# A change to a kernel

A Trainium2 kernel in Tile. Each change is traced through the code before it is run; then its result is given, and at the end why.

## The inputs

From the reference program:

~~~python
D_MODEL = 1024
BATCH = 1
SEQ = 512
DEPTH = 1
ATT_PATTERNS = ((128, 1), (512, 4), (2048, 16))
ATT_GROUPS = len(ATT_PATTERNS)
ATT_HEADS = 8
ATT_HEAD_DIM = 64
ATT_WIDTH = ATT_HEADS * ATT_HEAD_DIM
ATT_BLOCK = 128
RWKV_WIDTH = D_MODEL
RWKV_HEAD_DIM = 64
RWKV_HEADS = RWKV_WIDTH // RWKV_HEAD_DIM
DECAY_LORA = 64
AAA_LORA = 64
GATE_LORA = 160
D_FF = 2816
CONV_WIDTH = 3
N_BRANCHES = 2
ATT_IN = ATT_GROUPS * 3 * ATT_WIDTH
RWKV_IN = 3 * RWKV_WIDTH + DECAY_LORA + AAA_LORA + GATE_LORA
GATE_IN = N_BRANCHES * D_MODEL
N_IN = ATT_IN + RWKV_IN + GATE_IN
RMS_EPS = 1e-6
GN_EPS = 64e-5
kernel_name = 'hybrid_dilated_attn_rwkv7_convffn_adaln'
_drawn_inputs = setup_inputs
def setup_inputs(seed: int = 0) -> dict:
    key = jax.random.key(seed)
    ks = iter(jax.random.split(key, 32))
    f32 = jnp.float32
    L, D, C = DEPTH, D_MODEL, RWKV_WIDTH
    def nrm(shape, scale):
        return jax.random.normal(next(ks), shape, f32) * scale
    ramp = (jnp.arange(C, dtype=f32) / (C - 1)) ** 0.85
    inputs = {}
    inputs['x'] = nrm((BATCH, SEQ, D), 1.0)
    inputs['c'] = nrm((BATCH, D), 1.0)
    inputs['w_ada'] = nrm((L, D, 6 * D), 0.3 * D ** -0.5)
    inputs['b_ada'] = nrm((L, 6 * D), 0.02)
    inputs['norm1_w'] = 1.0 + nrm((L, D), 0.05)
    inputs['w_in'] = nrm((L, D, N_IN), D ** -0.5)
    inputs['b_gate'] = nrm((L, GATE_IN), 0.1)
    inputs['mu_shift'] = jax.random.uniform(next(ks), (L, RWKV_IN), f32)
    inputs['w0'] = -6.5 + 5.0 * ramp + nrm((L, C), 0.1)
    inputs['w2'] = nrm((L, DECAY_LORA, C), 0.1 * DECAY_LORA ** -0.5)
    inputs['a0'] = nrm((L, C), 0.1)
    inputs['a2'] = nrm((L, AAA_LORA, C), AAA_LORA ** -0.5)
    inputs['g2'] = nrm((L, GATE_LORA, C), GATE_LORA ** -0.5)
    inputs['k_k'] = 0.85 + nrm((L, C), 0.05)
    inputs['k_a'] = 1.0 + nrm((L, C), 0.05)
    inputs['r_k'] = nrm((L, RWKV_HEADS, RWKV_HEAD_DIM), 0.1)
    inputs['lnx_w'] = 1.0 + nrm((L, C), 0.05)
    inputs['lnx_b'] = nrm((L, C), 0.02)
    inputs['w_att_out'] = nrm((L, ATT_WIDTH, D), ATT_WIDTH ** -0.5)
    inputs['w_rwkv_out'] = nrm((L, C, D), C ** -0.5)
    inputs['w_o'] = nrm((L, D, D), D ** -0.5)
    inputs['norm2_w'] = 1.0 + nrm((L, D), 0.05)
    inputs['w_up'] = nrm((L, D, 2 * D_FF), D ** -0.5)
    inputs['conv_w'] = nrm((L, CONV_WIDTH, 2 * D_FF), CONV_WIDTH ** -0.5)
    inputs['conv_b'] = nrm((L, 2 * D_FF), 0.02)
    inputs['w_down'] = nrm((L, D_FF, D), D_FF ** -0.5)
    inputs['norm_f_w'] = 1.0 + nrm((D,), 0.05)
    return inputs
def setup_inputs(seed=0):
    import zlib
    import numpy as np
    out = dict(_drawn_inputs(seed))
    spreads = {}
    factors = {'b_ada': 3.007,
     'norm1_w': 5.862,
     'b_gate': 8.0,
     'w2': 64.0,
     'a0': 8.0,
     'k_k': 200.0,
     'k_a': 7.638,
     'lnx_w': 200.0,
     'lnx_b': 200.0,
     'norm2_w': 29.544,
     'conv_b': 64.0,
     'w0': 6.216}
    for name, (base, spread) in spreads.items():
        noise = np.random.default_rng([zlib.crc32(name.encode()), seed]).standard_normal(out[name].shape)
        drawn = base * np.exp(spread * noise) if base else spread * noise
        out[name] = __import__('jax').numpy.asarray(drawn.astype(out[name].dtype))
    for name, factor in factors.items():
        out[name] = (out[name] * factor).astype(out[name].dtype)
    return out
~~~

## The kernel

This version passes the check below. Parts that the changes do not touch are left out, as marked.

~~~python
import heapq
import math
from contextlib import ExitStack
import concourse.bass as bass
import concourse.tile as tile
from concourse import mybir
from concourse._compat import with_exitstack
from concourse.masks import make_identity
F32 = mybir.dt.float32
F32R = mybir.dt.float32r
AF = mybir.ActivationFunctionType
ALU = mybir.AluOpType
AX = mybir.AxisListType
PSUM = bass.MemoryType.PSUM
DRAM = bass.MemoryType.DRAM
P = 128
S = 512
D = 1024
KD = D // P
NT = S // P
FF = 2816
NFF = FF // P
ATT_W = 512
ATT_IN = 4608
RW_IN = 3360
GATE0 = ATT_IN + RW_IN
C = 64
NCH = S // C
BIG = 1e30
RMS_EPS = 1e-6
GN_EPS = 64e-5
# ... lines 32 to 38 stand in the diff
        self.out, self.dbg = out, dbg
        for k, v in ins.items():
            setattr(self, k, v)
        self.uid = 0
        self.unit, self.small = 0, []
    def n(self, s):
        self.uid += 1
        return f"{s}_{self.uid}"
    def dump(self, name, src):
        if self.dbg and name in self.dbg:
            self.nc.sync.dma_start(self.dbg[name], src)
    def mm(self, out, lhsT, rhs, start, stop):
        return self.nc.tensor.matmul(out, lhsT, rhs, start=start, stop=stop)
    def tr(self, out, in_, start=True, stop=True):
        self.nc.tensor.matmul(
            out, in_, self.ident[: in_.shape[0], : in_.shape[0]],
            is_transpose=True, start=start, stop=stop,
        )
    def gemm(self, out, lh, rh, kt, first=True, last=True):
        for k in range(kt):
            ah, al = lh(k)
            bh, bl = rh(k)
            self.mm(out, ah, bh, first and k == 0, False)
            self.mm(out, ah, bl, False, False)
            self.mm(out, al, bh, False, last and k == kt - 1)
    def gemm_ks(self, out, lh, rh, ks, kt):
        for k in ks:
            ah, al = lh(k)
            bh, bl = rh(k)
            self.mm(out, ah, bh, k == 0, False)
            self.mm(out, ah, bl, False, False)
            ins = self.mm(out, al, bh, False, k == kt - 1)
        return ins
    def gemm_g(self, out, lh, rh, kt):
        for k in range(kt):
# ... lines 74 to 78 left out
            yield
    def later(self, units, fn):
        self.uid += 1
        heapq.heappush(self.small, (self.unit + units, self.uid, fn))
# ... lines 83 to 85 left out
    def stream(self, items):
        nxt = next(items)
        w = nxt[1]()
        while nxt:
            level, _, body = nxt
            while level > self.level:
                yield False
            cw, nxt = w, next(items, None)
            w = nxt[1]() if nxt else None
            for _ in body(cw):
# ... lines 96 to 98 left out
                yield True
# ... lines 100 to 112 left out
        raw = (pool or self.wp).tile([P, size], F32, name=self.n("raw"), **(dict(tag="raw", bufs=2) | kw))
# ... lines 114 to 116 left out
    def split_w(self, raw, lo_eng=None, pool=None, tag="w", **kw):
# ... lines 118 to 120 left out
        for x in ("hi", "lo"):
            t = (pool or self.wp).tile([P, size], F32R, tag=tag + x, name=self.n(tag + x), **kw)
            hl.append(t[:, : kt * n].rearrange("p (k f) -> p k f", k=kt))
# ... lines 124 to 126 left out
    def wcol(self, src, kt, lo_eng=None):
        return self.split_w(self.load_w(src, kt, src.shape[1]), lo_eng)
    def consts(self):
        nc, ctx, tc = self.nc, self.ctx, self.tc
        self.cp = cp = ctx.enter_context(tc.tile_pool(name="cp", bufs=1))
        self.dr = ctx.enter_context(tc.tile_pool(name="dr", bufs=1, space=DRAM))
# ... lines 133 to 163 left out
    def vec_cols(self, b, items, pr, pp, q):
        nc = self.nc
        rows = pr.tile([P, P], F32, name=f"rows{b}", tag=f"rows{b}")
# ... lines 167 to 180 left out
    def vec_rest(self, pr, pp):
        nc, cp = self.nc, self.cp
        q = nc.sync
        self.vec_cols(1, [("mu", self.mu_shift[0], 26), ("w0", self.w0[0], 8), ("a0", self.a0[0], 8),
# ... lines 185 to 187 left out
                          ("norm2_w", self.norm2_w[0], 8)], pr, pp, q)
        self.vec_cols(2, [("cw0", self.conv_w[0][0], 44), ("cw1", self.conv_w[0][1], 44)], pr, pp, q)
        self.vec_cols(3, [("cw2", self.conv_w[0][2], 44), ("conv_b", self.conv_b[0], 44)], pr, pp, q)
# ... lines 191 to 222 left out
        raw = pool.tile([P, w], F32, tag="araw", name=self.n("araw"), **kw)
# ... lines 224 to 237 left out
    def ada_rest(self, accp, psp):
        nc = self.nc
        res = {}
        for part, name in ((2, "gt1"), (3, "sh2"), (4, "sc2"), (5, "gt2")):
            acc = accp.tile([P, D], F32, tag="acc", name=self.n("acc"))
            for k in range(KD):
                self.ada_step(acc, k, part * D, accp)
                yield
            if name in ("sh2", "sc2"):
                ps = psp(name)
                res[name] = self.ada_cols(ps, acc, name, part * D)
            else:
                row = accp.tile([1, D], F32, tag="row", name=self.n("row"), bufs=1)
                nc.sync.dma_start(row, self.b_ada[:, part * D : (part + 1) * D])
                for hf in range(2):
                    ps = psp(name)
# ... lines 254 to 264 left out
    def norm_T(self, xn, n, hi, lo, g, b, pool, psp):
        nc = self.nc
        for kq in range(0, KD, 4):
            ps = psp("tr")
# ... lines 269 to 279 left out
    def start(self, ctx):
# ... lines 281 to 283 left out
        ek = self.ek = ctx.enter_context(tc.tile_pool(name="ek", bufs=1, reuse_waits="tile"))
        es = ExitStack()
        st = es.enter_context(tc.tile_pool(name="st", bufs=2, side="right", reuse_waits="tile"))
        i_es = ExitStack()
        sx = i_es.enter_context(tc.tile_pool(name="sx", bufs=2, side="right", reuse_waits="tile"))
        sp = es.enter_context(tc.tile_pool(name="stps", bufs=2, space=PSUM, reuse_waits="tile"))
        psp = lambda s: sp.tile([P, 512], F32, tag="sp", name=self.n(s))
        self.vec_cols(0, [("c", self.c[0], 8), ("b_ada", self.b_ada[0], 48), ("norm1_w", self.norm1_w[0], 8)],
                      st, psp, nc.sync)
# ... lines 293 to 296 left out
        self.raws = [ek.tile([P, 2, 512], F32, tag="raw", name=self.n("raw"), bufs=4) for _ in range(4)]
# ... lines 298 to 303 left out
        for hf in range(2):
            acc.append(ada_half(1, hf))
# ... lines 306 to 317 left out
        def scale(hf):
            sc = self.ada_cols(self.mmp("ada"), acc[hf][0], f"sc1{hf}", D + hf * 512)
# ... lines 320 to 330 left out
        def rows(k):
            if k % 2 == 0:
                w.append([self.wp.tile([P, 2, 512], F32R, tag="w" + x, name=self.n("w" + x)) for x in ("hi", "lo")])
# ... lines 334 to 343 left out
        def turn(k):
            ps = psp("tr")
            for i in range(NT):
                self.tr(ps[:, i * P : (i + 1) * P], xt[i][:, k * P : (k + 1) * P], i == 0, i == NT - 1)
            t = st.tile([P, S], F32, tag=f"xnT{k}", name=self.n("xnT"), bufs=1)
            nc.scalar.copy(t, ps)
            xnT.append(t)
# ... lines 351 to 353 left out
        for k in range(4):
            turn(k)
# ... lines 356 to 358 left out
        with tc.issue_after(first.ins):
            for k in range(4, KD):
                turn(k)
# ... lines 362 to 370 left out
        with tc.issue_after(acc[3][1].ins):
            for hf in range(2):
                b = self.ada_cols(self.mmp("ada"), acc[2 + hf][0], f"sh1{hf}", hf * 512)
# ... lines 374 to 378 left out
        i_es.close()
# ... lines 380 to 387 left out
        for part in range(2):
            self.early.append(ek.tile([P, 2, S], F32, name=f"early{part}"))
# ... lines 390 to 395 left out
        es.close()
# ... lines 397 to 414 left out
    def attention(self, tick):
# ... lines 416 to 418 left out
        with ExitStack() as es:
            ap = es.enter_context(tc.tile_pool(name="ap", bufs=1, reuse_waits="tile"))
            wk = es.enter_context(tc.tile_pool(name="awk", bufs=2, reuse_waits="tile"))
            ps = es.enter_context(tc.tile_pool(name="aps", bufs=2, space=PSUM, reuse_waits="tile"))
# ... lines 423 to 439 left out
            def proj_T(g, part, hf, perm):
                t = wk.tile([P, 2, S], F32, tag=f"qk{part}{g}", name=self.n("qk"), bufs=1)
                for i in range(2):
                    tick()
                    hi, lo = self.wcol(self.w_in[0][:, g * 1536 + part * 512 + hf * 256 + i * P :][:, :P], KD)
                    pm = self.mmp("qk")
                    self.gemm(pm, lambda k: (hi[:, k, :], lo[:, k, :]), self.hT, KD)
                    dst, src = t[:, i, :], pm[:, :]
# ... lines 448 to 455 left out
            def proj_V(hf):
# ... lines 457 to 465 left out
                for b in range(0, 4, 2):
                    if hf:
                        tick()
                    pm = self.mmp("v")
                    for q in range(2):
                        tok = slice((b + q) * P, (b + q + 1) * P)
                        for k in range(KD):
                            for x, (a, w) in enumerate(((self.hhi, hi), (self.hlo, hi), (self.hhi, lo))):
                                self.mm(pm[:, q * 256 : q * 256 + 256], a[:, k, tok], w[:, k, :],
                                        q == 0 and k == 0 and x == 0, q == 1 and k == KD - 1 and x == 2)
                    nc.scalar.copy(t[:, b : b + 2, :], pm.rearrange("p (b f) -> p b f", b=2))
                return t
            def proj_V12(hf):
                t = wk.tile([P, 4, 512], F32, tag="v12", name=self.n("v12"), bufs=1)
                hi = [self.ek.tile([P, 2, 512], F32R, tag="raw", name=self.n("wvhi"), bufs=4) for _ in range(4)]
# ... lines 481 to 492 left out
                for b in range(4):
                    tick()
                    pm = self.mmp("v")
                    tok = slice(b, S, 4)
                    for k in range(KD):
                        wh, wl = hi[k // 2][:, k % 2, :], lo[k // 2][:, k % 2, :]
                        self.mm(pm, self.hhi[:, k, tok], wh, k == 0, False)
                        self.mm(pm, self.hlo[:, k, tok], wh, False, False)
                        self.mm(pm, self.hhi[:, k, tok], wl, False, k == KD - 1)
                    nc.scalar.copy(t[:, b, :], pm)
                return t
            def attend(gi, hf, blocks, mask, V, order=[(n, (0, 1)) for n in range(4)]):
                for n, tiles in order:
                    po = ps.tile([P, 256], F32, tag="po", name=self.n("po"))
                    for i in tiles:
                        pt = ps.tile([P, 2, 256], F32, tag="pt", name=self.n("pt"))
                        width = None
                        for h in range(2):
# ... lines 511 to 521 left out
                            pr = wk.tile([P, 256], F32, tag="pr", name=self.n("pr"))
                            nc.scalar.activation(pr[:, :width], sm[:, :width], AF.Exp, bias=mx, scale=-1.0,
                                                 accum_out=stt[gi][:, n, 1, hd : hd + 1])
                            for j in range(0, width, P):
                                self.tr(pt[:, h, j : j + P], pr[:, j : j + P],
# ... lines 527 to 559 left out
                return [hd(self.ek.tile([P, 2, S], F32R, tag="raw", name=n + str(y), bufs=4)) for y in range(3)]
            qkv = []
            for hf in range(2):
# ... lines 563 to 565 left out
                qkv.append((q, k, proj_V(hf)))
            self.start_rest(ps.tile([P, 256], F32, tag="po", name=self.n("bias")))
            for hf in (1, 0):
# ... lines 569 to 572 left out
                def blk0(i, h, rows, n):
# ... lines 574 to 576 left out
                    ks = slice(lo, lo + 256)
                    return [(qp[h][:, n * P : (n + 1) * P], x[h][:, ks], 0) for x in (kh, kl)], 256 - w, w
# ... lines 579 to 582 left out
            o.append(ap.tile([P, 4, ATT_W], F32, tag="o1", name="o1"))
# ... lines 584 to 601 left out
            for gi in range(2):
# ... lines 603 to 615 left out
                al.append(ea)
# ... lines 617 to 628 left out
        self.dump("att", self.att_d)
# ... lines 630 to 637 left out
    def rwkv(self, tail):
        nc, tc = self.nc, self.tc
        es = self.rw_ctx = ExitStack()
        rp = self.rp = es.enter_context(tc.tile_pool(name="rp", bufs=1, reuse_waits="tile"))
        self.cw = es.enter_context(tc.tile_pool(name="cw", bufs=2, reuse_waits="tile"))
        gpool = lambda es, g: es.enter_context(tc.tile_pool(name=f"gp{g}", bufs=4, reuse_waits="tile"))
        gp1 = gpool(es, 1)
        self.cps = es.enter_context(tc.tile_pool(name="cps", bufs=1, space=PSUM, reuse_waits="tile"))
        self.y_d = self.dr.tile([P, KD, S], F32, name="y_d")
# ... lines 647 to 652 left out
        self.ip = es.enter_context(tc.tile_pool(name="ip", bufs=1, reuse_waits="tile"))
        even = ExitStack()
# ... lines 655 to 659 left out
        pre = ExitStack()
        self.pp = rp = pre.enter_context(tc.tile_pool(name="pp", bufs=1, reuse_waits="tile"))
        self.pps = pre.enter_context(tc.tile_pool(name="pps", bufs=1, space=PSUM, reuse_waits="tile"))
        self.shbuf = [rp.tile([P, S + 1], F32, name=f"sh{i}") for i in range(2)]
        self.shi = 0
        for t in self.shbuf:
            nc.vector.memset(t[:, 0:1], 0.0)
        self.one0 = rp.tile([P, NCH, C + 1], F32, name="one0")
        nc.gpsimd.memset(self.one0, 1.0)
        nc.gpsimd.memset(self.one0[:, :, 0:1], 0.0)
        self.l2l = rp.tile([P, 2, P], F32R, name="l2l")
        nc.vector.tensor_scalar(self.l2l, self.ident.unsqueeze(1).to_broadcast([P, 2, P]), 0.0, 0.0,
                                op0=ALU.mult, op1=ALU.add)
        self.prs = [[{}, {}] for _ in range(4)]
        self.invs, self.gd, self.level = {}, [], 0
        gates = iter(range(KD, 2 * KD))
        def items():
            yield from self.lora()
            yield from self.pair(0, 0)
            yield from self.pair(0, 1)
            yield from self.pair(1, 0)
            yield from self.pair(1, 1)
            for _ in range(7):
                yield self.early_gate(next(gates))
            for lv, g in ((1, 2), (2, 3)):
                for i in range(2):
                    for _, w, body in self.pair(g, i):
                        yield lv, w, body
# ... lines 688 to 693 stand in the diff
            for g in range(2):
                self.steps(fill, self.back(g), self.chain(g))
                self.level += 1
            self.go(fill, 10 ** 6)
            assert not self.small
            pre.close()
            more = tail()
            self.level += 1
            self.steps(fill, self.back(2), self.chain(2))
            even.close()
            more()
            self.level += 1
            self.steps(fill, self.back(3), self.chain(3))
            self.go(fill, 10 ** 6)
            self.flush()
    def psx(self, s):
        return self.pps.tile([P, 512], F32, tag="px", name=self.n(s), bufs=2)
    def rcol(self, c0, n):
        return self.wcol(self.w_in[0][:, c0 : c0 + n], KD, lo_eng=self.nc.vector)
    def lora(self):
        nc = self.nc
        base = ATT_IN + 3 * D
        pp = self.pp
        def rates(w):
            pm = self.mmp("lw")
            yield from self.gemm_g(pm, lambda k: (w[0][:, k, :], w[1][:, k, :]), self.hT, KD)
            t = pp.tile([P, S], F32, tag="k", name=self.n("lt"), bufs=2)
            self.shift(pm, self.col["mu"][:, 24:25], self.omu[:, 24:25], t)
            nc.scalar.activation(t[:64, :], t[:64, :], AF.Tanh)
            nc.scalar.copy(self.lw[:64, :], t[:64, :])
            nc.scalar.copy(self.la[64:, :], t[64:, :])
# ... lines 725 to 731 stand in the diff
            self.shift(pm, mu, omu, t, rows=n)
            nc.scalar.activation(t, t, AF.Tanh, scale=0.5)
            nc.vector.tensor_scalar(t, t, 0.5, 0.5, op0=ALU.mult, op1=ALU.add)
            if n == P:
                self.split(t, self.sg0h, self.sg0l)
            else:
                nc.scalar.copy(self.sg1[:32, :], t)
                nc.scalar.copy(self.sg1[64:96, :], t)
                nc.vector.tensor_tensor(self.sg1[32:64, :], t, self.sg1[:32, :], op=ALU.subtract)
        cols = lambda c0, n: (lambda: self.wcol(self.w_in[0][:, base + c0 : base + c0 + n], KD))
        yield 0, cols(0, 128), rates
        yield 0, cols(128, 128), lambda w: gate(w, P, self.col["mu"][:, 25:26], self.omu[:, 25:26])
        yield 0, cols(256, 32), lambda w: gate(w, 32, self.col["mu2"], self.omu2)
    def early_gate(self, m):
        def body(w):
            t = self.pp.tile([P, S], F32, tag="ein", name=self.n("gs"))
            yield from self.gate(m, t, self.mmp, w)
            d = self.dr.tile([P, S], F32, name=f"gate_d{m}")
            self.nc.scalar.dma_start(d, t)
            self.gd.append(d)
        return 0, lambda: self.gate_w(m), body
    def pair(self, g, i):
        nc = self.nc
        m = 2 * g + i
        pp, gp = self.pp, self.gps[g % 2]
        ch = lambda a: a[:, m : m + 1]
        t512 = lambda s, pool=pp, **kw: pool.tile([P, S], F32, tag=s, name=self.n(s), **kw)
# ... lines 759 to 763 left out
        def proj(x, nm, w):
            pm = self.mmp(nm)
            yield from self.gemm_g(pm, lambda k: (w[0][:, k, :], w[1][:, k, :]), self.hT, KD)
            return pm
        def shifted(pm, x, out):
            self.shift(pm, self.col["mu"][:, x * 8 + m : x * 8 + m + 1], self.omu[:, x * 8 + m : x * 8 + m + 1], out)
# ... lines 770 to 775 left out
        def decay():
# ... lines 777 to 780 left out
            pw, pa = self.psx("pw"), self.psx("pa")
# ... lines 782 to 785 left out
            cs = pp.tile([P, NCH, C + 1], F32, tag="cs", name=self.n("cs"))
# ... lines 787 to 802 left out
        def weights(x, low=False):
            def w():
                if low:
                    l2 = pp.tile([P, 2, P], F32, tag="l2", name=self.n("l2"))
# ... lines 807 to 809 left out
                    d["l2"] = l2, pp.tile([P, 2, P], F32R, tag="l2h", name=self.n("l2h"))
                    nc.scalar.copy(d["l2"][1], l2)
                    self.later(4, decay)
                return self.rcol(ATT_IN + x * D + m * P, P)
            return w
        def key(w):
            d["ar"] = ar = half("ar", [4, P])
            d["bk"] = bk = pp.tile([P, NCH, P], F32, tag="bk", name=self.n("bk"))
            pm = yield from proj(1, "k", w)
            na, ein, pex = d["na"], d["ein"], d["pex"]
            k = t512("k", bufs=2)
            shifted(pm, 1, k)
# ... lines 822 to 834 left out
            def norm():
                pn = self.psx("pn")
# ... lines 837 to 843 left out
            self.later(9, norm)
        def receptance(w):
            pm = yield from proj(0, "r", w)
            r = t512("k", bufs=2)
            shifted(pm, 0, r)
            for q in range(2):
                t2 = slice(2 * q, 2 * q + 2)
                nc.vector.tensor_tensor(halves(d["ar"][q], 0), c8(r)[:, t2], d["pin"][:, t2], op=ALU.mult)
            rkp = t512("kk2")
            nc.vector.scalar_tensor_tensor(rkp, r, ch(self.col["r_k"]), d["km"], op0=ALU.mult, op1=ALU.mult)
            rh = pp.tile([P, S], F32R, tag="rh", name=self.n("rh"))
            rl = pp.tile([P, S], F32R, tag="rl", name=self.n("rl"))
            nc.scalar.copy(rh, rkp)
            nc.gpsimd.tensor_tensor(rl, rkp, rh, op=ALU.subtract)
            d["rk"] = rh, rl
            d["bkt"] = bkt = half("bkt", [4, P])
            def turn(q):
                pt = self.psx("pt")
                for cc in range(4):
                    self.tr(pt[:, cc * P : (cc + 1) * P], d["bk"][:, 4 * q + cc, :], cc == 0, cc == 3)
                nc.scalar.copy(fl(bkt[q]), pt)
            if i == 0:
                self.gts[g] = gp.tile([P, 2, 16, P], F32, tag="gt", name=self.n("gt"), bufs=1)
            d["gt"] = gt = self.gts[g][:, :, 8 * i : 8 * i + 8, :]
            def gram(q):
                pg = [self.psx(f"pg{h}") for h in range(2)]
                for cc in range(4):
                    col = (cc % 2) * 2 + cc // 2
                    for h in range(2):
                        rows = slice(64 * h, 64 * h + 64)
                        self.mm(pg[h][:, col * P : (col + 1) * P], d["bk"][rows, 4 * q + cc, :],
                                d["ar"][q][rows, cc, :], cc == 0, cc == 3)
                for h in range(2):
                    nc.vector.tensor_tensor(
                        gt[:, :, 4 * q + h : 4 * q + h + 3 : 2, :], pg[h].rearrange("p (e c n) -> p e c n", e=2, c=2),
# ... lines 879 to 886 stand in the diff
            pm = yield from proj(2, "v", w)
            d["v"] = v = gp.tile([P, S], F32, tag="v", name=self.n("v"), bufs=2)
            shifted(pm, 2, v)
            def bonus():
                pb = self.psx("pb")
                for n, x in enumerate(d["rk"]):
                    self.mm(pb, self.bones, x, n == 0, n == 1)
                bv = t512("km")
                nc.vector.tensor_tensor(bv, pb, v, op=ALU.mult)
                d["bvd"] = self.dr.tile([P, S], F32, name=f"bv{m}")
                nc.gpsimd.dma_start(d["bvd"], bv)
            self.later(5, bonus)
        yield 0, weights(1, True), key
        yield 0, weights(0), receptance
        yield 0, weights(2), value
    def inverse(self, g):
        nc, pp = self.nc, self.ip
        gt = self.gts[g]
        def blk(e, b, b2):
            x0 = 64 if e == 0 else 0
            return gt[x0 + 32 * b : x0 + 32 * b + 32, e, :, x0 + 32 * b2 : x0 + 32 * b2 + 32]
        quads = [(e, b, (64 if e == 0 else 0) + 32 * b) for b in range(2) for e in range(2)]
        rn = pp.tile([P, 32], F32, tag="rn", name=self.n("rn"))
        sq = pp.tile([P, 2, 16], F32, tag="sq2", name=self.n("sq2"))
        nc.gpsimd.tensor_copy(sq, self.sqs[g].unsqueeze(1).to_broadcast([P, 2, 16]))
        nc.vector.transpose(rn, sq.rearrange("p s y -> p (s y)"))
        ld = pp.tile([P, 32, 16], F32, tag="lr", name=self.n("ld"))
# ... lines 914 to 935 left out
    def back(self, g):
        nc, pp = self.nc, self.ip
# ... lines 938 to 945 left out
        pe = self.cps.tile([P, 512], F32, tag="t", name=self.n("pe"))
# ... lines 947 to 952 left out
        yield 2
# ... lines 954 to 960 left out
    def chain(self, g):
        nc, cw = self.nc, self.cw
        prs = self.prs[g]
        ps = lambda s, **kw: self.cps.tile([P, 512], F32, tag=s, name=self.n(s), **kw)
# ... lines 965 to 988 left out
        def gate_w(i):
            m = prs[i]["m"]
            g2 = cw.tile([P, 2, P], F32, tag="g2", name=self.n("g2"), bufs=1)
            nc.sync.dma_start(g2[:, 0, :], self.g2[0][:P, m * P : (m + 1) * P])
            for q in range(3):
                nc.sync.dma_start(g2[32 * q : 32 * q + 32, 1, :], self.g2[0][P:, m * P : (m + 1) * P])
            g2h = cw.tile([P, 2, P], F32R, tag="g2h", name=self.n("g2h"), bufs=1)
            g2l = cw.tile([P, P], F32R, tag="g2l", name=self.n("g2l"), bufs=1)
            self.split(g2[:, 0, :], g2h[:, 0, :], g2l)
            nc.scalar.copy(g2h[:96, 1, :], g2[:96, 1, :])
            nc.gpsimd.tensor_tensor(g2h[64:96, 1, :], g2[64:96, 1, :], g2h[64:96, 1, :], op=ALU.subtract)
            return g2h, g2l
        def gate(i):
            g2h, g2l = g2[i]
            pg = ps("t")
            self.mm(pg, g2h[:, 0, :], self.sg0h, True, False)
            self.mm(pg, g2h[:, 0, :], self.sg0l, False, False)
            self.mm(pg, g2l, self.sg0h, False, False)
            self.mm(pg, g2h[:96, 1, :], self.sg1, False, True)
            gg[i] = cw.tile([P, S], F32, tag="gg", name=self.n("gg"), bufs=1)
            nc.scalar.copy(gg[i], pg)
        def turn(i):
            m = prs[i]["m"]
            py = ps("t")
            for t in range(4):
                self.tr(py[:, t * P : (t + 1) * P], yts[t][:, i * P : (i + 1) * P], t == 0, t == 3)
            y = ys[i] = cw.tile([P, S], F32, tag="y", name=self.n("y"), bufs=2)
            nc.sync.dma_start(y, prs[i]["bvd"])
            nc.vector.scalar_tensor_tensor(y, py, self.col["lnx_w"][:, m : m + 1], y,
                                           op0=ALU.mult, op1=ALU.add)
        def out(i):
# ... lines 1020 to 1026 stand in the diff
        for c in range(NCH):
            e, q, cp = c % 2, c // 4, (c % 4) // 2
            r0, x0 = (0, 64) if e == 0 else (64, 0)
            R, X = slice(r0, r0 + 64), slice(x0, x0 + 64)
            gt = lambda i, h, rows, cols: prs[i]["gt"][rows, e, 4 * q + 2 * cp + h, cols]
            uv = uvs.pop(c)
            xy = ps("xy", bufs=2)
            if c:
                for i in range(2):
                    self.mm(xy[:, i * P : (i + 1) * P], prs[i]["ar"][q][:, c % 4, :], mbd[i], i == 0, False)
            for j, (i, h, cs) in enumerate(hs):
                self.mm(xy[X, cs], gt(i, h, R, X), uv[R, cs], c == 0 and j == 0, j == 3)
            xs = cw.tile([P, 256], F32, tag="xs", name=self.n("xs"), bufs=1)
            nc.scalar.copy(xs[X, :], xy[X, :256])
            if 0 < c < NCH - 1:
                mp = cw.tile([P, 2, P], F32, tag="mp", name=self.n("mp"), bufs=1)
# ... lines 1043 to 1053 stand in the diff
                            j < 2, j > 1)
                for i in range(2):
                    ws, pc = w[:, i * P : (i + 1) * P], prs[i]["pc"][:, c : c + 1]
                    if c:
                        nc.vector.scalar_tensor_tensor(mbd[i], ws, pc, mp[:, i, :], op0=ALU.mult, op1=ALU.add)
                    else:
                        nc.vector.tensor_scalar(mbd[i], ws, pc, 0.0, op0=ALU.mult, op1=ALU.add)
            for j, (i, h, cs) in enumerate(hs):
                self.mm(xy[R, cs], gt(i, h, slice(0, P), R), uv[:, cs], c == 0 and j == 0, j == 3)
            nc.scalar.copy(yts[c // 2][R, :], xy[R, :256])
            if e:
                self.later(1, lambda t=c // 2: norm(t))
            if c == 0:
                g2[0] = gate_w(0)
# ... lines 1068 to 1085 stand in the diff
    def gate_w(self, m):
        return self.wcol(self.w_in[0][:, GATE0 + m * P : GATE0 + (m + 1) * P], KD)
    def gate(self, m, t, psp, w):
        pg = psp("pg")
        yield from self.gemm_g(pg, lambda k: (w[0][:, k, :], w[1][:, k, :]), self.hT, KD)
        self.nc.scalar.activation(t, pg, AF.Tanh, bias=self.bgh[:, m : m + 1], scale=0.5)
    def gates(self):
        self.p = []
        def body(m, w):
            self.p.append(self.pp2.tile([P, S], F32, name=f"gate{m}", tag=f"gate{m}"))
            yield from self.gate(m, self.p[m], self.psb, w)
        return [(3, lambda m=m: self.gate_w(m), lambda w, m=m: body(m, w)) for m in range(KD)]
    def early_gates(self, pool):
        self.tr_ = [pool.tile([P, S], F32, name=f"gate{m}", tag=f"gate{m}") for m in range(KD, 2 * KD)]
        for t, d in zip(self.tr_, self.gd):
            self.nc.sync.dma_start(t, d)
    def att_load(self, pool, lp):
        self.ahi = pool.tile([P, 4, S], F32R, name="ahi", tag="ahi")
        self.alo = pool.tile([P, 4, S], F32R, name="alo", tag="alo")
        for k in range(4):
            t = lp.tile([P, S], F32, tag="ld", name=self.n("ld"), bufs=2)
            self.nc.sync.dma_start(t, self.att_d[:, k, :])
            self.split(t, self.ahi[:, k, :], self.alo[:, k, :])
    def att_out(self):
        def body(m, w):
            pa = self.psb("pa")
            yield from self.gemm_g(pa, lambda k: (w[0][:, k, :], w[1][:, k, :]),
                                   lambda k: (self.ahi[:, k, :], self.alo[:, k, :]), 4)
# ... lines 1114 to 1139 stand in the diff
            if m + 2 < KD:
                ahead.append(block(m + 2))
            t = self.tr_[m]
            nc.vector.scalar_tensor_tensor(t, t, 1.0, pr, op0=ALU.add, op1=ALU.mult)
            nc.gpsimd.tensor_tensor(t, t, self.p[m], op=ALU.add)
            nc.scalar.activation(self.mhi[:, m, :], t, AF.Copy, scale=0.5)
            nc.vector.scalar_tensor_tensor(self.mlo[:, m, :], t, 0.5, self.mhi[:, m, :],
                                           op0=ALU.mult, op1=ALU.subtract)
            self.load_wo(wpool, m)
    def tok_gemm(self, pt, n, xk, w, ks, kt, halves=(0, 1)):
        sl = slice(n * P, (n + 1) * P)
        for k in ks:
            xh, xl = xk(k)
            wh, wl = w[k]
            for hf in halves:
                cs = slice(hf * 512, hf * 512 + 512)
                self.mm(pt[hf], xh[:, sl], wh[:, cs], k == 0, False)
                self.mm(pt[hf], xh[:, sl], wl[:, cs], False, False)
                ins = self.mm(pt[hf], xl[:, sl], wh[:, cs], False, k == kt - 1)
        return ins
    def row_w(self, src, k, **kw):
        hi, lo = self.split_w(self.load_w(src[k * P : (k + 1) * P, :], 1, D), **kw)
        return hi[:, 0, :], lo[:, 0, :]
    def load_wo(self, pool, k):
        hl = []
        for x in ("hi", "lo"):
            hl.append(pool.tile([P, D], F32R, name=f"wo{x}{k}", tag=f"wo{x}{k}"))
        raw = self.load_w(self.w_o[0][k * P : (k + 1) * P, :], 1, D)[:, 0, :]
        self.split(raw, *hl)
        self.wo.append(hl)
    def mix_out(self, xp, hp2, tp, psx, psn):
# ... lines 1171 to 1176 left out
        for n in range(NT):
            x1 = xp.tile([P, D], F32, name=f"x1_{n}", tag=f"x1_{n}")
            nc.sync.dma_start(x1, self.x[0][n * P : (n + 1) * P, :])
            pt = [psx("o") for _ in range(2)]
            part = lambda ks, *hf: self.tok_gemm(
                pt, n, lambda k: (self.mhi[:, k, :], self.mlo[:, k, :]), self.wo, ks, KD, hf)
# ... lines 1183 to 1188 left out
            for hf, cs in enumerate(cols):
                mid = 4 if n and hf == 1 else 0
                if mid:
                    ins = part(range(mid), hf)
                    with self.tc.issue_after(ins.ins):
                        turn()
# ... lines 1195 to 1199 left out
            self.x1.append(x1)
# ... lines 1201 to 1204 left out
            turn = lambda n=n, xn=xn: self.norm_T(xn, n, self.h2hi, self.h2lo, self.g2c, self.ada2["sh2"], tp, psn)
        yield
        with self.tc.high_priority(HN), self.tc.issue_after(self.u0_at.ins):
            turn()
    def up_prod(self, pu, w, c0, c1, ks=range(KD)):
        cs = slice(c0, c1)
        return self.gemm_ks(pu[:, cs], lambda k: (w[0][:, k, :], w[1][:, k, :]),
                            lambda k: (self.h2hi[:, k, cs], self.h2lo[:, k, cs]), ks, KD)
# ... lines 1213 to 1215 left out
    def ffn_first(self, pool, psx):
        pus, ws = [psx("u0") for z in range(2)], []
        for z in range(2):
            ws.append(self.up_w(z, 0, pool=pool if z else None))
            for ks in ((range(2), range(2, KD)) if z else (range(KD),)):
                ins = self.up_prod(pus[z], ws[z], 0, S - P, ks)
                if z and ks[0] == 0:
                    self.u0_at = ins
        yield
# ... lines 1225 to 1227 left out
    def ffn_up(self, fp, up, psx):
# ... lines 1229 to 1231 left out
        cw = [self.col[f"cw{j}"] for j in range(3)]
# ... lines 1233 to 1239 left out
        for f in range(NFF):
            pus = self.u0
            if f:
                pus = [psx("u") for z in range(2)]
# ... lines 1244 to 1248 left out
            self.split(us[0], self.fhi[:, f, :], self.flo[:, f, :])
    def ffn_down(self, xp, op, psx):
        nc = self.nc
        g2 = xp.tile([P, D], F32, name="gt2b", tag="gb")
# ... lines 1253 to 1255 left out
        pt = [[psx("o") for _ in range(2)] for _ in range(NT)]
# ... lines 1257 to 1274 left out
                if hf and n == NT - 1:
                    nc.vector.tensor_scalar(u[:, cs], u[:, cs], rs, 0.0, op0=ALU.mult, op1=ALU.add)
                else:
                    nc.scalar.activation(u[:, cs], u[:, cs], AF.Copy, scale=rs)
                (nc.scalar if hf and n == NT - 1 else nc.sync).dma_start(self.out[n * P : (n + 1) * P, cs], u[:, cs])
        for n in range(NT):
            t = op.tile([P, D], F32, name=self.n("xo"), tag="xo")
            u = op.tile([P, D], F32, name=self.n("uo"), tag="uo", bufs=4)
            ss = op.tile([P, 2], F32, name=self.n("ss"), tag="ss2")
            for hf in range(2):
                cs = slice(hf * 512, hf * 512 + 512)
                self.tok_gemm(pt[n], n, fk, w, range(last, NFF), NFF, (hf,))
                nc.vector.tensor_tensor(t[:, cs], pt[n][hf], g2[:, cs], op=ALU.mult)
                nc.vector.tensor_tensor(t[:, cs], t[:, cs], self.x1[n][:, cs], op=ALU.add)
                jk = op.tile([P, 512], F32, name=self.n("jk"), tag="jk")
                nc.scalar.activation(jk, t[:, cs], AF.Square, accum_out=ss[:, hf : hf + 1])
                nc.vector.tensor_tensor(u[:, cs], t[:, cs], nf[:, cs], op=ALU.mult)
                if hf == 0 and n:
                    finish(*done)
            done = (n, u, ss)
        finish(*done)
@with_exitstack
def hybrid_layer_kernel(ctx, tc, out, *args, dbg=None):
    ins = dict(zip(_INS, args))
    L = Layer(ctx, tc, ins, out, dbg)
    pool = lambda name, bufs=1, **kw: tc.tile_pool(name=name, bufs=bufs, reuse_waits="tile", **kw)
    L.consts()
    L.wp = ctx.enter_context(pool("wp", 2))
# ... lines 1303 to 1311 stand in the diff
            L.attention(lambda: next(ada, None))
            for _ in ada:
                pass
        right = ExitStack()
        att = ExitStack()
        def tail():
# ... lines 1318 to 1325 stand in the diff
        L.early_gates(right.enter_context(pool("gtp", side="right")))
        L.rw_ctx.close()
    wide = ExitStack()
    mp = wide.enter_context(pool("mp"))
# ... lines 1330 to 1335 stand in the diff
    h2 = hp2.__enter__()
    u0 = ExitStack()
    uw = u0.enter_context(pool("uw", side="right"))
    with ExitStack() as es:
        tp = es.enter_context(pool("ntp", 2, side="right"))
        mix = L.mix_out(x1p, h2, tp, psum(es, "ops", 4), psum(es, "nps", 2))
        next(mix)
        first = L.ffn_first(uw, psum(u0, "u0ps", 2, side="right"))
        next(first)
        for g in (mix, first):
            next(g, None)
    wide.close()
    fp = ctx.enter_context(pool("fp"))
    with ExitStack() as es:
        L.ffn_up(fp, es.enter_context(pool("up")), psum(es, "ups", 4))
    u0.close()
    hp2.__exit__(None, None, None)
    with ExitStack() as es:
        L.ffn_down(x1p, es.enter_context(pool("op", 2, side="right")), psum(es, "dps", 8))
_INS = ['x', 'c', 'w_ada', 'b_ada', 'norm1_w', 'w_in', 'b_gate', 'mu_shift', 'w0', 'w2', 'a0', 'a2', 'g2',
        'k_k', 'k_a', 'r_k', 'lnx_w', 'lnx_b', 'w_att_out', 'w_rwkv_out', 'w_o', 'norm2_w', 'w_up',
        'conv_w', 'conv_b', 'w_down', 'norm_f_w']
_OUTS = [((1, 512, 1024), 'float32')]
def kernel(**inputs):
    import numpy as _np
    import concourse.bacc as _bacc
    import concourse.tile as _tile
    from concourse import mybir as _mybir
    from concourse.bass_utils import run_bass_kernel_spmd as _run
    nc = _bacc.Bacc("TRN2", target_bir_lowering=False, num_devices=1)
    arrays, args = {}, []
    for name in _INS:
        a = _np.ascontiguousarray(inputs[name])
        arrays[f"in_{name}_dram"] = a
        args.append(nc.dram_tensor(f"in_{name}_dram", a.shape, _mybir.dt.from_np(a.dtype), kind="ExternalInput").ap())
    outs = []
    for i, (shape, dtype) in enumerate(_OUTS):
        dt = _mybir.dt.from_np(_np.dtype(dtype))
        outs.append(nc.dram_tensor(f"out_{i}_dram", shape, dt, kind="ExternalOutput").ap())
# ... lines 1375 to 1378 left out
~~~

## The check

Each version is built for the chip and then run in the instruction-level simulator with its race detector on. The run must end, and the outputs must be finite and agree with the reference within bounds. A version can fail by a data race, a semaphore race, a deadlock, NaN or inf, wrong values, a read of memory that it has not written, or a refusal by the build. The simulator fills memory that was never written with NaN and refuses most reads of bytes that still belong to an earlier tile. Tile gives a tile its slot at its first write; tiles of one tag take their slots in the order in which the code first writes them, while other ready work may be reordered; a deadlock over slots is found when the kernel is built. The race detector takes semaphore waits and drains, with what follows from them, as order. Queue order serves between TensorE's matmuls and transposes, except in the row-tile case below; on another engine it does not order a compute instruction's write after an earlier compute instruction's read, whatever the distance. It also counts as data races, when nothing orders them, two engines on one PSUM bank and 32-partition quadrant, reads included; two matmuls from different row tiles of one tiling mode into one bank and quadrant; and two Pool instructions in which different Q7 cores both read or both write the same 16 partitions, the cores being counted from each operand's start partition. A wait on an engine's compute instruction covers its earlier compute instructions. Most reads of SBUF or PSUM bytes last written under another tensor's name are refused, padding included.

## Change 1, to the kernel above

~~~diff
--- before.py
+++ after.py
@@ -32,7 +32,7 @@
 HALF_DECAY = 0.5 * math.exp(-0.5)
 HN = 100
 HC = 4000
-GAP = (2, 2, 2)
+GAP = ((2, 2, 2),) * 3 + ((2, 1, 2),)
 class Layer:
     def __init__(self, ctx, tc, ins, out, dbg=None):
         self.ctx, self.tc, self.nc = ctx, tc, tc.nc
@@ -688,6 +688,7 @@
             yield 2, *self.early_gate(next(gates))[1:]
             yield from self.gates()
             yield from self.att_out()
+            yield from self.rwkv_ahead()
         fill = self.stream(items())
         with tc.manual_schedule(engines={mybir.EngineType.PE}):
             self.go(fill, 24 + 48 + 48 + 8)
@@ -725,7 +726,7 @@
             nc.vector.tensor_tensor(self.lw[64:, :], t[:64, :], self.lw[:64, :], op=ALU.subtract)
             nc.vector.tensor_tensor(self.la[:64, :], t[64:, :], self.la[64:, :], op=ALU.subtract)
         def gate(w, n, mu, omu):
-            pm = self.mmp("lg")
+            pm = (self.mmp if n == P else self.psx)("lg")
             yield from self.gemm_g(pm[:n, :], lambda k: (w[0][:, k, :], w[1][:, k, :]), self.hT, KD)
             t = pp.tile([P, S], F32, tag="km", name=self.n("lt"))
             t = t[:n, :]
@@ -879,8 +880,8 @@
                         self.mask.unsqueeze(2).to_broadcast([P, 2, 2, P]), op=ALU.mult)
                 if i == 1 and q == 1:
                     self.inverse(g)
-            self.later(2, lambda: turn(0))
-            self.later(5, lambda: turn(1))
+            self.later(3, lambda: turn(0))
+            self.later(6, lambda: turn(1))
             self.later(7, lambda: gram(0))
             self.later(10, lambda: gram(1))
         def value(w):
@@ -1020,7 +1021,10 @@
             m = prs[i]["m"]
             nc.vector.scalar_tensor_tensor(ys[i], ys[i], self.col["lnx_b"][:, m : m + 1], gg[i],
                                            op0=ALU.add, op1=ALU.mult)
-            nc.sync.dma_start(self.y_d[:, m, :], ys[i])
+            if g < 2:
+                nc.sync.dma_start(self.y_d[:, m, :], ys[i])
+            else:
+                self.split(ys[i], self.yhi[:, m, :], self.ylo[:, m, :])
         g2, gg, ys = {}, {}, {}
         values(0)
         yield 2
@@ -1043,11 +1047,11 @@
                 for i in range(2):
                     nc.gpsimd.tensor_scalar(mp[:, i, :], mbd[i], prs[i]["pc"][:, c : c + 1], 0.0,
                                             op0=ALU.mult, op1=ALU.add)
-            yield GAP[0]
+            yield GAP[g][0]
             for j, (i, h, cs) in enumerate(hs):
                 self.mm(u[X, cs], gt(i, h, X, X), xs[X, cs], j == 0, j == 3)
             nc.scalar.copy(uv[X, :], u[X, :])
-            yield GAP[1]
+            yield GAP[g][1]
             if c < NCH - 1:
                 for j, (i, h, cs) in enumerate(hs):
                     self.mm(w[64 * h : 64 * h + 64, cs], prs[i]["bkt"][q][:, c % 4, 64 * h : 64 * h + 64], uv[:, cs],
@@ -1068,18 +1072,13 @@
                 self.later(8, lambda: gate(0))
             if c == NCH - 1:
                 g2[1] = gate_w(1)
-                self.later(8, lambda: turn(0))
-                self.later(9, lambda: out(0))
-                self.later(10, lambda: turn(1))
-                self.later(12, lambda: gate(1))
-                self.later(13, lambda: (out(1), self.after_chain(g)))
+                due = (10, 14, 10, 7)[g]
+                for n, fn, i in ((0, turn, 0), (1, out, 0), (3, turn, 1), (5, gate, 1), (6, out, 1)):
+                    self.later(due + n, lambda fn=fn, i=i: fn(i))
             yield 1
             if e and c < NCH - 1:
                 values(c + 1)
-            yield GAP[2] - 1
-    def after_chain(self, g):
-        if g > 1:
-            self.load_y(self.yp, range(KD - 2) if g == 2 else range(KD - 2, KD))
+            yield GAP[g][2] - 1
     def split(self, src, hi, lo):
         self.nc.scalar.copy(hi, src)
         self.nc.vector.tensor_tensor(lo, src, hi, op=ALU.subtract)
@@ -1114,26 +1113,34 @@
             self.nc.vector.scalar_tensor_tensor(self.p[m], self.p[m], 1.0, pa, op0=ALU.add, op1=ALU.mult)
         return [(4, lambda m=m: self.wcol(self.w_att_out[0][:, m * P : (m + 1) * P], 4),
                  lambda w, m=m: body(m, w)) for m in range(KD)]
-    def load_y(self, pool, ks):
-        if ks[0] == 0:
-            self.yhi = pool.tile([P, KD, S], F32R, name="yhi", tag="yhi")
-            self.ylo = pool.tile([P, KD, S], F32R, name="ylo", tag="ylo")
-        for k in ks:
+    def load_y(self, pool):
+        self.yhi = pool.tile([P, KD, S], F32R, name="yhi", tag="yhi")
+        self.ylo = pool.tile([P, KD, S], F32R, name="ylo", tag="ylo")
+        for k in range(4):
             t = pool.tile([P, S], F32, tag="ld", name=self.n("ld"), bufs=2)
             self.nc.sync.dma_start(t, self.y_d[:, k, :])
             self.split(t, self.yhi[:, k, :], self.ylo[:, k, :])
+    def rwkv_prod(self, w, pr, ks):
+        yk = lambda k: (self.yhi[:, k, :], self.ylo[:, k, :])
+        return self.gemm_ks(pr, lambda k: (w[0][:, k, :], w[1][:, k, :]), yk, ks, KD)
+    def rwkv_w(self, m):
+        return self.wcol(self.w_rwkv_out[0][:, m * P : (m + 1) * P], KD)
+    def rwkv_ahead(self):
+        self.ahead = []
+        def body(w):
+            pr = self.mmp("pr")
+            self.ahead.append((w, pr))
+            for k in range(KD - 2):
+                self.rwkv_prod(w, pr, [k])
+                yield
+        return [(4, lambda m=m: self.rwkv_w(m), body) for m in range(2)]
     def rwkv_out(self, mpool, wpool, psp):
         nc = self.nc
         self.mhi = mpool.tile([P, KD, S], F32R, name="mhi", tag="mhi")
         self.mlo = mpool.tile([P, KD, S], F32R, name="mlo", tag="mlo")
         self.wo = []
-        yk = lambda k: (self.yhi[:, k, :], self.ylo[:, k, :])
-        prod = lambda w, pr, ks: self.gemm_ks(pr, lambda k: (w[0][:, k, :], w[1][:, k, :]), yk, ks, KD)
-        late = KD - 2
-        block = lambda m: (self.wcol(self.w_rwkv_out[0][:, m * P : (m + 1) * P], KD), psp("pr"))
-        ahead = [block(m) for m in range(2)]
-        for w, pr in ahead:
-            prod(w, pr, range(late))
+        late, ahead, prod = KD - 2, self.ahead, self.rwkv_prod
+        block = lambda m: (self.rwkv_w(m), psp("pr"))
         for m in range(KD):
             w, pr = ahead.pop(0)
             prod(w, pr, range(late if m < 2 else 0, KD))
@@ -1303,9 +1310,10 @@
     def psum(es, name, bufs, **kw):
         p = es.enter_context(pool(name, bufs, space=PSUM, **kw))
         return lambda s: p.tile([P, 512], F32, tag=name, name=L.n(s))
+    mm = ExitStack()
+    L.mmp = psum(mm, "mm", 2)
     with ExitStack() as mix:
         L.hp = mix.enter_context(pool("hp"))
-        L.mmp = psum(mix, "mm", 2)
         with ExitStack() as es:
             L.start(es)
             ada = L.ada_rest(es.enter_context(pool("accp", 2)), L.mmp)
@@ -1318,8 +1326,9 @@
             L.psb = psum(att, "bps", 2, side="right")
             L.pp2 = right.enter_context(pool("pp2", side="right"))
             def more():
-                L.yp = right.enter_context(pool("yp", side="right"))
-                L.att_load(att.enter_context(pool("attp", side="right")), L.yp)
+                yp = right.enter_context(pool("yp", side="right"))
+                L.att_load(att.enter_context(pool("attp", side="right")), yp)
+                L.load_y(yp)
             return more
         L.rwkv(tail)
         att.close()
@@ -1330,6 +1339,7 @@
     wo = wide.enter_context(pool("wo"))
     with ExitStack() as es:
         L.rwkv_out(mp, wo, psum(es, "yps", 4, side="right"))
+    mm.close()
     right.close()
     x1p = ctx.enter_context(pool("x1p", side="right"))
     hp2 = pool("hp2", side="right")
~~~

### Trace

1. Hunks in order.
- `GAP` becomes one triple per chain; only chain 3 has a 1 in the middle.
- `items()` gains `rwkv_ahead()`, two level-4 entries.
- `gate` takes `psx` (tag "px", 2 banks) for the 32-row case, where it took `mmp`.
- `turn` in `receptance` moves from 2 and 5 units to 3 and 6.
- `out(i)` in chains 2 and 3 splits into `yhi`/`ylo` and no longer stores to `y_d`.
- The yields read `GAP[g]`.
- The end-of-chain calls move to `due + n`, and `after_chain` goes.
- `load_y` covers k 0..3 only. `rwkv_prod`, `rwkv_w` and `rwkv_ahead` are new, and `rwkv_out` takes `self.ahead`.
- The "mm" PSUM pool moves to its own stack and closes after `rwkv_out`. `more()` calls `load_y`.

2. GAP. `g` runs 0..3 and the tuple has 3 + 1 entries, so every index exists. `yield GAP[g][2] - 1` gives 1 in each chain. One trip c costs 2+2+1+1 = 6 units in chains 0 to 2 and 2+1+1+1 = 5 in chain 3.

3. PSUM space. At the level-4 stage the open pools are mm (2 banks), `cps` and `psb` (2). This is the set the old nesting also had open there, because `mix` enclosed `rwkv`. In `rwkv_out`, `L.rw_ctx.close()` and `att.close()` have run, so mm 2 + yps 4 = 6 of 8 banks. Next come ops 4, nps 2, u0ps 2 = 8, and `mm.close()` stands before them. Stack order: mm is opened before cps and closed after it, and yps is on the right side. The space closes.

4. The 32-row `gate` on "px". Does it hold a bank while others need two? `stream` calls `w = nxt[1]()` before it runs `body(cw)`. For the third lora item, `nxt` is pair (0,0)'s first item, whose `weights(1, True)` runs `self.later(4, decay)`. The gate body then yields once per k, eight times. So about unit 4 `decay` is traced between the gate's matmuls, and it makes `pw, pa = self.psx("pw"), self.psx("pa")`. Three px tiles are live in the trace: lg, pw, pa, over two banks. PE order is manual, so the lg matmuls for later k stand behind those of pa.

5. Does that cycle? lg takes one bank at k = 0 and pw takes the other. pa must wait for a bank. It cannot be lg's, since lg is read by `shift` after k = 7. It can be pw's, if pw's matmuls are all issued before pa's first and its readers need nothing of pa. Slots are given at first write, so pa may take whichever bank is free. pw's readers run on engines outside `manual_schedule(engines={PE})`, so nothing printed places them behind pa. The matmuls and readers of pw and pa are left out. A cycle would need interleaved pw and pa matmuls, or a pw reader that depends on pa; the printed lines show neither. The place stays open as the main risk, and it costs a stall at least.

6. `receptance` delays. `gram(0)` is at 7 and `turn(1)` now at 6, each a single traced unit that evacuates the px banks it takes (one in `turn`, two in `gram`). `turn` reads `d["bk"]`. The next `bk` is first written in the next pair's `key`, long after `gram(1)` at 10, which reads `bk` too. The next pair's decay at 4 falls between the two turns, as before; it is traced whole and holds no px tile across a unit. Closed.

7. `due`. Let U be the unit at c = 7. For g = 2 the chain ends at U+2. For g = 2: turn(0) at U+10, out(0) 11, turn(1) 13, gate(1) 15, out(1) 16. `self.yhi` is created in `more()`, which runs when the chain's steps have ended, about U+2; out(0) at 11 comes after. The old `after_chain` at 13 needed `self.yp` from the same call.

8. Single-buffer tags across chains 2→3. Back(3) yields at least 2, `values(0)` is followed by `yield 2`, then gaps of 2 and 1, so `gate_w(0)` comes at U+9 or later, before `gate(1)` at 15. The new g2h has to wait for gate(1)'s matmul on PE. Is a matmul that needs the new g2h ahead of it? `gate(0)` is due 8 later, U+17 or more, behind 15. The waiting copies sit on engines whose work is not in manual order. `gg`: out(0) at 11 precedes gate(1) at 15. For 0→1, gate(1) is at 15 against a `gate(0)` at U+16 or later. For 1→2 `go(fill, 10 ** 6)` and `assert not self.small` stand between, so 14+6 is harmless.

9. yts, should it be single-buffered: chain 3's c = 0 copy waits for turn(1) at U+13. The xy tag has two buffers, and the third xy, at c = 2, is written at U+2+2+2+10 = U+16 or later, behind 13. Tag "t" with `pe`: back(3) begins at U+2, and its one printed yield ends at U+4, before turn(0) at 10. Lines 947 to 960 are left out.

10. Loop closures: `lambda fn=fn, i=i` binds both. `out` reads `gg[i]` after gate(i), so the order is kept.

11. `y_d`. Chains 0 and 1 write m = 2g+i = 0..3. `load_y` reads k 0..3, traced after those stores, through a Tile DRAM tile whose dependencies are tracked. Columns 4..7 are written by `self.split(ys[i], self.yhi[:, m, :], ...)`. ScalarE writes hi and VectorE writes lo, all SBUF and all 128 partitions, legal for both.

12. `rwkv_ahead` reads k 0..5. Columns 4 and 5 are written by chain 2's outs at U+11 and U+16. Level 4 opens after U+2. `att_out` has eight items of four units = 32, so the first product is at U+34 or later. First read follows last write in the trace, so Tile sees a read after write. Columns 6 and 7 come from chain 3, with `due` 7, before `self.flush()` ends, and `rwkv_out` starts after that.

13. Accumulation. Body: k = 0 starts, k = 5 has stop False. `prod(w, pr, range(6, KD))` continues with start False and stops at 7. Each pr fills one bank of mm and nothing else starts in it: the Trainium skill's PSUM page says a `first_mm` clears the whole bank, and no other mmp call follows the early gates at level 2. att_out uses `psb`.

14. Weights. The two ahead blocks hold both whi/wlo slots. Nothing loads after them: `next(items, None)` is None. In `rwkv_out`, m = 0 finishes its product, and only then `ahead.append(block(2))` wants slot 0. `load_wo` uses its own tags for hi and lo. For m = 1, the second ahead block is popped with `late`, right as `m < 2`. m = 2..7 start from 0 in a yps bank.

15. `rwkv_ahead` returns a list, `yield from` takes it, and `self.ahead = []` is set then. `body(w)` matches `nxt[1]()`. `more()` keeps yp on the right stack below attp, with unchanged tile sizes.

16. Weighing. The riskiest access is the px bank held by the 32-row gate while decay takes two more; were it to fail, it would be a slot deadlock at build. What lets it pass is that the first-write rule allows pa the bank pw gives back. The new `yhi` reads are covered by the 32 att_out units. Forecast: it passes, with the deadlock as the remaining doubt.

Verdict before the run: it passes the check (chance of passing: 72 in 100).

### Result

The version deadlocked.

~~~text
DeadlockException: Deadlock detected!
Tile g2_937_4891 (needed by I-4892, InstDMACopy from kernel.py::993) is waiting for a slot of tag 'g2' of pool 'cw' (bufs=1); all of that tag's slots are held by g2_908_4727.
Tile g2h_909_4732 (needed by I-4734, InstTensorCopy from kernel.py::1083) is waiting for a slot of tag 'g2h' of pool 'cw' (bufs=1); all of that tag's slots are held by g2h_830_4279.
Tile u_932_4842 (needed by I-4843, InstMemset from kernel.py::971) is waiting for a slot of tag 'u' of pool 'cps' (bufs=1); all of that tag's slots are held by u_824_4225.
Tile whi_604_3140 (needed by I-3142, InstTensorCopy from kernel.py::124) is waiting for a slot of tag 'whi' of pool 'wp' (bufs=2); all of that tag's slots are held by whi_585_3035, whi_593_3080.
Tile cs_642_3280 (needed by I-3281, InstMemset from kernel.py::788) is waiting for a slot of tag 'cs' of pool 'pp' (bufs=1); all of that tag's slots are held by cs_598_3105.
Tile raw_633_3239 (needed by I-3240, InstDMACopy from kernel.py::115) is waiting for a slot of tag 'raw' of pool 'wp' (bufs=2); all of that tag's slots are held by raw_603_3138, raw_615_3187.
Tile pa_597_3100 (needed by I-3102, InstMatmult from kernel.py::51) is waiting for a slot of tag 'px' of pool 'pps' (bufs=2); all of that tag's slots are held by lg_595_3084, pw_596_3099.
Tile l2_681_3438 (needed by I-3439, InstDMACopy from kernel.py::809) is waiting for a slot of tag 'l2' of pool 'pp' (bufs=1); all of that tag's slots are held by l2_630_3232.
Tile l2h_631_3237 (needed by I-3238, InstTensorCopy from kernel.py::812) is waiting for a slot of tag 'l2h' of pool 'pp' (bufs=1); all of that tag's slots are held by l2h_590_3076.
If the tiles on a line above must be live at the same time, raise bufs= for their tag or give some of them another tag.
  line 1385, in kernel: with _tile.TileContext(nc) as tc:
~~~

## Trying a fix

Steps 4 and 5 found it: `pa_597` waits for `px` (bufs=2), held by `lg_595` and `pw_596`; `pw` is likely kept by a reader or matmul behind `pa`. The repair tried here keeps `lg` out of `px` across its yields; `mmp` already serves the 128-row gate.

~~~diff
--- before.py
+++ after.py
@@ -727,5 +727,5 @@
             nc.vector.tensor_tensor(self.la[:64, :], t[64:, :], self.la[64:, :], op=ALU.subtract)
         def gate(w, n, mu, omu):
-            pm = (self.mmp if n == P else self.psx)("lg")
+            pm = self.mmp("lg")
             yield from self.gemm_g(pm[:n, :], lambda k: (w[0][:, k, :], w[1][:, k, :]), self.hT, KD)
             t = pp.tile([P, S], F32, tag="km", name=self.n("lt"))
~~~

With `lg` back in the two "mm" banks, `decay` finds both `px` banks for `pw` and `pa`, and the later `lg` matmuls need no bank behind them. The other printed `px` users make and read their tiles within one unit. What remains is the end of the chains: `due`, the single `g2h`, `gg` and `t` slots, the early `mm` accumulation, and left-out lines of `back` and `steps`. Counted units keep these in order, so a pass is likely. Chance of passing: 85 in 100.

The patched version passed the check.

The run confirms the cure: with the 32-row `gate` back in `mmp`, the build orders every instruction and the check passes, though the patched version was not run on a chip. It gives up one line of the change, the move of that accumulator to "px"; the rest stays. The forecast's "early `mm` accumulation" and `due` passed with it. What keeps `pw` is a guess at left-out lines, marked "likely".

## Why change 1 failed

The rule that decides the case: under `manual_schedule` PE keeps the traced order, and a slot is freed only after its tile's last use. So a matmul that waits for a slot never gets one where every holder of that tag's slots still needs work that stands behind that matmul. The order is read from `tc.manual_schedule(engines={mybir.EngineType.PE})`, and the message names the waiting tile and both holders. Before the change, lg lived in `mmp`, which left both "px" slots to `decay`.

On a chip. The build stops while the instructions are being ordered, so no program exists and nothing reaches a chip.

The trace in hindsight. Step 5 went wrong, after step 4 had correctly counted three px tiles over two banks. It noted that pa could take pw's bank only if pw's matmuls were all issued before pa's first and its readers needed nothing of pa. It found no printed line that showed this, and still let the case lean to a pass: "The place stays open as the main risk, and it costs a stall at least." Step 16 then relied on "the bank pw gives back", which no step had established.

The printed code did not support that pass. `pw, pa = self.psx("pw"), self.psx("pa")` makes both tiles in one statement; that alone gives neither a slot, since a slot is given at the first write, but it leaves open that both are live together. And lg's later matmuls cannot pass pa's in the manual PE order. The safe count was two needed and one left. The patched version passed with `due` and the `gate(0)` delay of 8 untouched, so the order that steps 7 to 9 argued for needed no repair.

To carry over. When an accumulator that lives across yields moves to another PSUM tag under a manual PE order, count that tag's slots against every deferred body traced between its matmuls. What decides is each tile's first write and last use, not the statement that makes it; where those lines are not shown, count the tiles as live together.
